# A change to a kernel

A Trainium2 kernel in raw Bass. Each change is traced through the code before it is run; then its result is given, and at the end why.

## The inputs

From the reference program:

~~~python
D_MODEL = 2048
BATCH = 1
SEQ = 256
DEPTH = 1
D_HGRN = D_MODEL // 2
HGRN_HEAD_DIM = 128
HGRN_HEADS = D_HGRN // HGRN_HEAD_DIM
D_CONV = D_MODEL - D_HGRN
D_MIX = D_HGRN + D_CONV
CONV_WIDTH = 3
CHUNK = 64
D_FF = -(-8 * D_MODEL // (3 * 256)) * 256
EPS = 1e-6
SPLIT_SIZES = (D_HGRN, D_HGRN, D_HGRN, D_HGRN, D_HGRN, D_CONV, D_CONV, D_CONV)
D_IN_PROJ = sum(SPLIT_SIZES)
SPLIT_OFFSETS = [int(o) for o in np.cumsum(SPLIT_SIZES)[:-1]]
N_HEADS_MLA = 8
Q_LORA_RANK = 512
KV_LORA_RANK = 512
QK_NOPE_DIM = 128
QK_ROPE_DIM = 64
QK_HEAD_DIM = QK_NOPE_DIM + QK_ROPE_DIM
V_HEAD_DIM = 128
MLA_WIDTH = N_HEADS_MLA * V_HEAD_DIM
N_HEADS_SB = 8
SB_HEAD_DIM = 128
SB_WIDTH = N_HEADS_SB * SB_HEAD_DIM
D_FF_2 = -(-8 * D_MODEL // (3 * 256)) * 256
D_IN = Q_LORA_RANK + KV_LORA_RANK + QK_ROPE_DIM + 3 * SB_WIDTH + 2 * D_MODEL
Q_BLOCK = 128
ROPE_THETA = 10000.0
_drawn_inputs = setup_inputs
def setup_inputs(seed=0):
    out = dict(first_inputs(seed))
    for name, value in second_inputs(seed + 1).items():
        if name != "x":
            out[name + "_2"] = value
    return out
def setup_inputs(seed=0):
    import zlib
    import numpy as np
    out = dict(_drawn_inputs(seed))
    spreads = {}
    factors = {'hgrn_norm_w': 6.934,
     'ffn_norm_w': 4.356,
     'final_norm_w': 2.677,
     'g_norm1_2': 7.138,
     'g_norm2_2': 4.209,
     'g_q_latent_2': 8.0,
     'g_kv_latent_2': 8.0,
     'g_q_head_2': 8.0,
     'g_k_head_2': 8.0}
    for name, (base, spread) in spreads.items():
        noise = np.random.default_rng([zlib.crc32(name.encode()), seed]).standard_normal(out[name].shape)
        drawn = base * np.exp(spread * noise) if base else spread * noise
        out[name] = __import__('jax').numpy.asarray(drawn.astype(out[name].dtype))
    for name, factor in factors.items():
        out[name] = (out[name] * factor).astype(out[name].dtype)
    return out
~~~

## The kernel

This version passes the check below. Parts that the changes do not touch are left out, as marked.

~~~python
from contextlib import ExitStack
from dataclasses import dataclass
import numpy as np
import concourse.bass as bass
from concourse import mybir
P = 128
S = 256
D = 2048
KT = D // P
EPS = 1e-6
BIG = -1.0e30
ALU = mybir.AluOpType
ACT = mybir.ActivationFunctionType
F32 = mybir.dt.float32
F32R = mybir.dt.float32r
I32 = mybir.dt.int32
AX_X = mybir.AxisListType.X
RAW = 4
HL = 4
AHEAD = HL - 1
NSTAT = 320
SKEW = 4
SPARE = 4
WARM = 14
LIFE = 14
KB = 1024
VEC_COLS = (
# ... lines 28 to 31 left out
VEC_AT = {}
NVEC = 0
# ... lines 34 to 36 left out
PARTS = ((0, 6), (6, 11))
ADA_BATCHES = (range(8), range(8, 16), range(16, 20), range(20, 24))
XT_AT = (0, 2, 4, 6, 8, 10, 12, 16)
# ... lines 40 to 51 left out
    def add(kind, arg, name, nb, groups, lhs, kts=None):
        kts = kts or [4 * g + i for g in groups for i in range(4)]
        blocks.append(Block(kind, arg, name, nb, tuple(groups), lhs, tuple(kts), len(blocks)))
    def ffn(f, w_gu, w_dn, lhs):
        for part, (f0, f1) in enumerate(PARTS):
            for j in range(f0, f1):
                add("fgate", (f, j), w_gu, j, range(4), lhs)
                add("fup", (f, j), w_gu, 11 + j, range(4), lhs)
            for j in range(4):
                add("fdown", (f, part, j), w_dn, j, range(f0, f1), "a", list(range(4 * (f1 - f0))))
    at = {"q": 0, "ff": 2, "fb": 4, "i": 6, "gate": 8, "b": 10, "c": 12, "h": 14}
    for g in range(2):
        for kind in ("q", "ff", "fb", "i", "gate", "c", "h", "b"):
# ... lines 65 to 80 left out
    for i, key in enumerate(("qs", "ks")):
# ... lines 82 to 126 left out
    def start_of(self, *key):
        b = self.at[key]
        return next(c for c, ch in enumerate(self.chunks) if ch[0] is b and ch[1] == 0)
# ... lines 130 to 174 left out
    def end(self, *key):
        return self.last[self.at[key].index, 1] + 1
    def begin(self, *key):
        return self.first[self.at[key].index]
    def buffers(self):
        self.buf, self.after, ring = {}, {}, []
# ... lines 181 to 208 left out
    def unit_free(self, u):
        if u in self.ada_base:
            return self.ada_base[u] + 1
        return self.split_at[self.last_chunk[u]] + 1
class Dry:
    def __getattr__(self, name):
        def op(*args, **kwargs):
            return self
        return op
class Counts:
    def __init__(self, sem):
        self.sem, self.sems = sem, {}
        self.value, self.n = {}, {}
        self.bank, self.banks = {}, 0
        self.real = False
    def of(self, name):
        if name not in self.sems:
            self.sems[name] = self.sem("s_" + name)
        return self.sems[name]
    def ev(self, name, *key):
        self.n[name] = self.n.get(name, 0) + 1
        if not self.real:
            assert (name,) + key not in self.value, (name, key)
            self.value[(name,) + key] = self.n[name]
        return self.of(name), 1
    def on(self, name, *key):
        if not self.real:
            return self.of(name), 1
        return self.of(name), self.value[(name,) + key]
    def again(self):
        self.real, self.n, self.banks = True, {}, 0
def two_block_kernel(nc, a, out):
    ctx = ExitStack()
    with ctx:
        def sem(name):
            return ctx.enter_context(nc.semaphore(name))
        pl = Plan({n: v.shape[0] for n, v in a.items()})
        bk = Counts(sem)
        ev, on = bk.ev, bk.on
        top = [nc.sbuf_base + (-nc.sbuf_base) % 64]
        def nbytes(shape):
            return int(np.prod(shape[1:])) * 4
        def at(name, shape, dt, offset):
            assert offset + nbytes(shape) <= nc.sbuf_usable_end, (name, offset)
            return nc.alloc_sbuf_tensor_at(name, shape, dt, offset=offset)
        def take(n):
            o = top[0]
            top[0] += n + (-n) % 64
            return o
        def new(name, shape, dt=F32):
            return at(name, shape, dt, take(nbytes(shape)))
# ... lines 260 to 264 left out
        hH = new("hH", [P, KT, S], F32R)
        hL = new("hL", [P, KT, S], F32R)
# ... lines 267 to 275 left out
        adaF = new("adaF", [P, 96])
        posi = new("posi", [P, 2], I32)
        freq = new("freq", [P, 32])
        T, TR = [], []
# ... lines 280 to 284 left out
        AD = [at(f"adacc{i}", [P, 512], F32, ada_at + 2 * KB * i) for i in range(2)]
# ... lines 286 to 293 left out
        TA = new("TA", [P, 2048])
        TB = new("TB", [P, 1024])
        ST = new("ST", [P, 2, 4, P])
        sx_at = top[0]
        SX = new("SX", [P, 2, 4, P])
        KC = at("KC", [P, 1024], F32, sx_at)
        Vv = new("Vv", [P, 2, 512])
        Gg = new("Gg", [P, 2, 512])
        U = new("U", [P, 4, S + 2])
# ... lines 303 to 308 left out
        for i, kt in enumerate((20, 0, 4, 8)[:SPARE]):
# ... lines 310 to 314 left out
        AUX = [new("aux", [P, 512]), T[4]] + AD
# ... lines 316 to 334 left out
        NS = [at(f"square{m}", [P, 512], F32, ya_at + 2 * KB * m) for m in range(2)]
# ... lines 336 to 341 left out
        banks = [ctx.enter_context(nc.psum_tensor(f"bank{i}", [P, 512], F32)) for i in range(8)]
# ... lines 343 to 345 left out
        def visit(v):
            return sem_visit, v + 1
        def acc(b, m):
            return banks[2 * (b.index % 2) + m]
        def summed(b, m):
            return acc(b, m)[:, :].rearrange("p (a b) -> p b a", b=2)
        def plain(t):
            return t.rearrange("p (b a) -> p b a", b=2)
        def acc_free(b, m):
            return sem_acc[2 * (b.index % 2) + m], 1
        def acc_read(b, m):
            return sem_acc[2 * (b.index % 2) + m], pl.acc_n[b.index, m] + 1
        def next_bank(e, *key):
            n = bk.banks
            bk.banks += 1
            bk.bank[key] = n
            if n >= 4:
                e.wait_ge(sem_side[n % 4], n // 4)
            return banks[4 + n % 4]
        def side(*key):
            return banks[4 + bk.bank.get(key, 0) % 4]
        def side_free(*key):
            return sem_side[bk.bank.get(key, 0) % 4], 1
        def side_read(*key):
            n = bk.bank.get(key, 0) if not bk.real else bk.bank[key]
            return sem_side[n % 4], n // 4 + 1
        def raw_here(u):
            return sem_raw[u % RAW], 16 * (u // RAW + 1)
# ... lines 374 to 381 left out
        def vc(name, i=0, n=1):
            return vec[:, VEC_AT[name] + i:VEC_AT[name] + i + n]
        stat_n = [0]
        def cols(n):
            b = stat_n[0]
            stat_n[0] += n
            assert stat_n[0] <= NSTAT
            return b
        def sc(b, n=1):
            return stat[:, b:b + n]
# ... lines 392 to 402 left out
        def f(ap):
            return ap.bitcast(F32)
        def v4(t):
            return t[:, :].rearrange("p (a b) -> p a b", a=4)
        def v8(t):
            return t[:, :].rearrange("p (a b) -> p a b", a=8)
        def tok_half(t3, m):
            return t3.rearrange("p (a b) -> p a b", a=4)[:, :, P * m:P * m + P]
        def pair_ap(t, base, n, h):
            ap = t[:, :, :]
            return bass.AP(tensor=ap.tensor, offset=ap.offset + base,
                           ap=[list(ap.ap[0]), [2 * h, n // (2 * h)], [1024 + h, 2], [1, h]])
        def narrow(t, side_by_side, lo):
            if not side_by_side:
                return t.rearrange("p (k n) -> p k n", n=64)
            return t.rearrange("p a b -> p (a b)").rearrange("p (k h n) -> p k h n", h=2, n=64)[:, :, lo, :]
        SQ = T + AD[:1]
        def ev_tmp(b, m):
            return T[2 * (b.index % 2) + m]
        def ffn_tmp(j, m):
            return T[2 * (j % 2) + m]
        H0 = [pl.end("fb", g) + 6 for g in range(2)]
        SELECT = pl.begin("ff", 0) + 9
# ... lines 426 to 431 left out
        SK = pl.skew
        SLOTS = len(pl.visits) + 4
        blocks = pl.blocks
        def live(s):
            for b in blocks:
                t = s - pl.last[b.index, 1] - 1
                if 0 <= t < LIFE:
                    yield b, t
        def late0(b):
            return 5 if b.index == 0 else 0
        def hlev(u):
            lev = (u - 3) // 3 - 1
            return lev if u % 3 == 0 and -1 <= lev <= 6 else None
        EVT = ("q", "h", "b")
        def ada_part(js):
            i = ADA_BATCHES.index(js)
            whole = kpe[:, :, :].rearrange("p a b -> p (a b)") if i == 0 else late_part[:, :]
            return whole[:, 64 * (i == 3):64 * (i == 3) + 16 * len(js)]
        def tensor_program(e):
            def turn(o, i, n=P):
                return e.transpose(o, i, ident[0:n, 0:n])
            def turn_tokens(b, m, key):
                t, o = ev_tmp(b, m), next_bank(e, *key)
                for k in range(4):
                    ins = turn(o[:, P * k:P * k + P], t[:, P * k:P * k + P])
                ins.then_inc(*ev("pe_turn", *key))
            def turn_pair(src, k0, key):
                o = next_bank(e, *key)
                for i in range(2):
                    for m in range(2):
                        ins = turn(o[:, P * (2 * i + m):P * (2 * i + m) + P], src(m)[:, P * (k0 + i):P * (k0 + i) + P])
                ins.then_inc(*ev("pe_turn", *key))
# ... lines 464 to 550 left out
            def values(h, v, key, t, done):
                s = T[4 + h % 3]
                if t == 4:
                    e.wait_ge(*done)
                    o = next_bank(e, key, h, "turn")
                    for k in range(3):
                        ins = turn(o[:, P * k:P * k + P], s[:, P * k:P * k + P])
                    ins.then_inc(*ev("pe_head", key, h, "turn"))
                elif t == 6:
                    e.wait_ge(*side_read(key, h, "turn"))
                    o, sl = next_bank(e, key, h, "y"), slice(P * h, P * h + P)
                    e.matmul(o[:, 0:S], v[:, 0, sl], s[:, 0:S], start=True, stop=False)
                    e.matmul(o[:, P:S], v[:, 1, sl], s[:, S:384], start=False, stop=True).then_inc(
                        *ev("pe_head", key, h, "y"))
            def mla_head(h, t):
                if t == 0:
                    if h == 0:
                        e.wait_ge(*side_read("rope", "k", 1))
                        e.wait_ge(*side_read("rope", "q", 1))
                    o = next_bank(e, "mla", h, "score")
                    for lo, hi, qa, ke in ((0, 128, 0, 128), (128, 384, 128, 256)):
                        e.matmul(o[:, lo:hi], qn[:, h, qa:qa + P], kn[:, h, 0:ke], start=True, stop=False)
                        ins = e.matmul(o[:, lo:hi], qr[:, h, qa:qa + P], kr[:, h // 2, 0:ke], start=False, stop=True)
                    ins.then_inc(*ev("pe_head", "mla", h, "score"))
                else:
                    values(h, vm, "mla", t, on("dve_head", "mla", h, "p"))
            def sb_head(h, t):
                if t == 0:
                    if h == 0:
                        e.wait_ge(*side_read(pl.at["heads", "ks", 1].index, 1))
                    o = next_bank(e, "sb", h, "score")
                    e.matmul(o[:, 0:P], qs[:, h, 0:P], ks[:, h, 0:P], start=True, stop=True)
                    e.matmul(o[:, P:384], qs[:, h, P:S], ks[:, h, :], start=True, stop=True).then_inc(
                        *ev("pe_head", "sb", h, "score"))
                else:
                    values(h, vs, "sb", t, on("dve_head", "sb", h, "p"))
            def side_work(s):
# ... lines 588 to 617 left out
                        mla_head(h, s - MLA0 - 3 * h)
                    if s - SB0 - 3 * h in (0, 4, 6):
                        sb_head(h, s - SB0 - 3 * h)
                for w, v0 in enumerate(SK):
                    if s == v0 + 7:
                        norm_first(w, 0, 0)
                        norm_first(w, 0, 1)
                for part in (2, 5):
                    j = (s - GT0[part] - 1) // 2
                    if (s - GT0[part] - 1) % 2 == 0 and 0 <= j < 4:
                        e.wait_ge(*on("dve_gt", part, j, "lo"))
                        tb = 0 if part == 2 else 5
                        o = next_bank(e, "gt", part, j)
                        e.matmul(o[:, :], ones_r[:, :], TR[tb][:, :], start=True, stop=False)
                        e.matmul(o[:, :], ones_r[:, :], TR[tb + 1][:, :], start=False, stop=True).then_inc(
                            *ev("pe_gt", part, j))
            def norm_first(w, m, p):
                y, c0 = T[2 * m + p // 2], S * (p % 2)
                if p % 2 == 0:
                    e.wait_ge(*(on("act_norm", w, m, "y1") if p else on("dve_norm", w, m, "y0")))
                o = next_bank(e, "norm", w, m, p)
                turn(o[:, 0:P], y[:, c0:c0 + P])
                turn(o[:, P:S], y[:, c0 + P:c0 + S]).then_inc(*ev("pe_norm", w, m, p))
            def norm_rest(w, j, p):
                if p == 0:
                    e.wait_ge(*on("act_norm", w, j, "rest"))
                    e.wait_ge(*on("dve_norm", w, j, "rest"))
                o = next_bank(e, "norm", w, j, p)
                for i in range(2):
                    for m in range(2):
                        c0 = S * p + P * i
                        ins = turn(o[:, P * (2 * i + m):P * (2 * i + m) + P], T[2 * (j - 2) + m][:, c0:c0 + P])
                ins.then_inc(*ev("pe_norm", w, j, p))
            def amid(v):
                for w, v0 in enumerate(SK):
                    k = v - v0
                    if k == 7:
                        norm_first(w, 0, 2)
                        norm_first(w, 0, 3)
                    elif k in (11, 12):
                        norm_first(w, 1, 2 * (k - 11))
                        norm_first(w, 1, 2 * (k - 11) + 1)
                    elif 14 <= k <= 17:
                        norm_rest(w, 2 + (k - 14) // 2, (k - 14) % 2)
            def left_here(b, i, ci, m):
                kt = b.kts[2 * ci + i]
                if b.index == 0:
                    if m == 0:
                        e.wait_ge(*on("dve_h1", kt))
                elif b.kind == "out" and b.arg == (0,) and i == 0 and m == 0:
                    if kt < 8:
                        e.wait_ge(*side_read("hturn", kt // 4, kt % 4 // 2))
                    elif kt % 4 == 0:
                        e.wait_ge(*on("dve_conv", kt // 4 - 2, "lo", 1))
                elif b.kind == "fgate" and b.arg == (1, 0) and i == 0 and m == 0:
                    e.wait_ge(*side_read(pl.at["out", kt // 4].index, kt % 4 // 2))
                elif b.kind == "fdown" and b.arg[2] == 0 and i == 0 and kt % 4 == 0 and m == 0:
                    up = pl.at["fup", b.arg[0], PARTS[b.arg[1]][0] + kt // 4].index
                    e.wait_ge(*side_read(up, 0))
                    e.wait_ge(*side_read(up, 1))
                elif (b.kind == "latent" and b.arg == (0,) or b.kind == "fgate" and b.arg == (2, 0)) and i == 0:
                    w = 0 if b.kind == "latent" else 1
                    if kt < 8:
                        e.wait_ge(*on("dve_norm", w, m, kt // 2, "lo"))
                    elif m == 0:
                        e.wait_ge(*on("dve_norm", w, kt // 4, kt % 4 // 2, "lo"))
                elif (b.kind == "uqr" or b.kind == "nope" and b.arg == ("k", 0)) and i == 0 and m == 0:
                    e.wait_ge(*side_read(pl.at["latent", 0 if b.kind == "uqr" else 1].index, ci))
                elif b.kind == "mla" and b.arg == (0,) and i == 0 and m == 0:
                    e.wait_ge(*on("dve_ya", ci))
                elif b.kind == "sb" and b.arg == (0,) and i == 0 and m == 0:
                    e.wait_ge(*side_read("sb", 2 * ci + 1, "y"))
                elif b.kind == "out2" and b.arg == (0,) and i == 0 and m == 0 and kt % 4 == 0:
                    e.wait_ge(*side_read(pl.at["sb", kt // 4].index, 0))
                    e.wait_ge(*side_read(pl.at["sb", kt // 4].index, 1))
            def pairs(w, i):
                return w[:, i, :].rearrange("p (b a) -> p a b", b=2)
            def products(v):
                c, ms, _ = pl.visits[v]
                b, ci, u, hf = pl.chunks[c]
                wh, wl, (xh, xl) = whi[pl.buf[c]], wlo[pl.buf[c]], halves[b.lhs]
# ... lines 699 to 735 left out
        def scalar_program(e):
            def cast(c):
# ... lines 738 to 751 left out
                if b.kind == "kpe":
                    for k, w in enumerate((whi, wlo)):
                        e.copy(narrow(w[i][:, :, :], True, 0), narrow(raw[u % RAW][:, k, :], False, 0)).then_inc(
                            *ev("act_hi", c, k))
                    return
                e.copy(whi[i][:, :, :], raw[u % RAW][:, 2 * hf:2 * hf + 2, :]).then_inc(*ev("act_hi", c, 0))
            def feature(kt):
                if kt in XT_AT:
                    e.wait_ge(sem_xT[XT_AT.index(kt)], 16)
                e.activation(hH[:, kt, :], xT[:, kt, :], ACT.Copy, bias=0.0, scale=vc("attn_norm_w", kt)).then_inc(
                    *ev("act_h1", kt))
            def scaled_high(hi, key, k0, gname):
                o = side(*key)
                e.wait_ge(*on("pe_turn", *key))
                for i in range(2):
                    ins = e.activation(hi[:, k0 + i, :], o[:, S * i:S * i + S], ACT.Copy, bias=0.0, scale=vc(gname, k0 + i))
                ins.then_inc(*ev("act_half", *key))
            def block_side(b, t):
# ... lines 770 to 787 left out
                elif kind in ("q", "h") and t == 2:
                    for m in range(2):
                        e.wait_ge(*on("pe_turn", b.index, m))
                        d = tok_half(qT[:, :], m) if kind == "q" else U[:, :, 1 + P * m:1 + P * m + P]
                        e.copy(d, v4(side(b.index, m))).then_inc(*side_free(b.index, m))
                elif kind in ("ff", "fb") and t in (2, 3):
                    m, z = t - 2, int(kind == "ff")
# ... lines 795 to 821 left out
                elif kind == "fup" and t == 2:
                    f_, j = b.arg
                    k0 = 4 * (j - PARTS[j >= 6][0])
                    for m in range(2):
                        e.wait_ge(*on("pe_turn", b.index, m))
                        e.copy(aH[:, k0:k0 + 4, P * m:P * m + P], v4(side(b.index, m))).then_inc(
                            *ev("act_half", b.index, m))
                elif kind == "fdown" and b.arg[:2] == (1, 1) and b.arg[2] < 3 and t == 1:
# ... lines 830 to 902 left out
                elif kind == "heads" and t == 2:
                    d, n = (qs if b.arg[0] == "qs" else ks), b.arg[1]
                    for m in range(2):
                        e.wait_ge(*on("pe_turn", b.index, m))
                        e.copy(d[:, 4 * n:4 * n + 4, P * m:P * m + P], v4(side(b.index, m))).then_inc(
                            *side_free(b.index, m))
                elif kind == "gl" and t == (3 if b.arg[0] == 3 else 0):
# ... lines 910 to 918 left out
                elif kind == "sb" and t in (2, 3):
                    m, j = t - 2, b.arg[0]
                    e.wait_ge(*on("pe_turn", b.index, m))
                    e.copy(hH[:, 4 * j:4 * j + 4, P * m:P * m + P], v4(side(b.index, m))).then_inc(
                        *ev("act_half", b.index, m))
                elif kind == "out2" and b.arg[0] < 3 and t == 1:
# ... lines 925 to 929 left out
            def hgrn(g, u):
                lev = hlev(u)
                if lev == -1:
                    for m in range(2):
                        e.wait_ge(*on("pe_hgrn", g, -1, m))
                        e.copy(ST[:, m, :, :], v4(side("lev", g, -1, m))).then_inc(*side_free("lev", g, -1, m))
                elif u == 4:
                    e.copy(KC[:, :], pair_ap(Kx, 0, 1024, 1)).then_inc(*ev("act_kc", g, 0))
# ... lines 938 to 942 left out
                elif u in (27, 28):
                    z = u - 27
                    e.wait_ge(*on("pe_sx", g, z))
                    e.copy(SX[:, z, :, :], v4(side("sx", g, z))).then_inc(*side_free("sx", g, z))
                elif u in (29, 30):
                    m = u - 29
                    e.wait_ge(*on("pe_hout", g, m))
                    e.activation(T[m][:, :], side("hout", g, m)[:, :], ACT.Square, bias=0.0, scale=1.0).then_inc(
                        *ev("act_sq", "hout", g, m))
                elif u in (35, 36):
                    scaled_high(mH, ("hturn", g, u - 35), 4 * g + 2 * (u - 35), "hgrn_norm_w")
            def mla_head(h, t):
                s, k = T[4 + h % 3], b_mx[h % 3]
                if t == 1:
                    e.wait_ge(*on("dve_head", "mla", h, "max"))
                    e.activation(s[:, 0:P], s[:, 0:P], ACT.Exp, bias=sc(k), scale=1.0, accum_out=sc(k + 2))
                    e.activation(s[:, P:384], s[:, P:384], ACT.Exp, bias=sc(k + 1), scale=1.0,
                                 accum_out=sc(k + 3)).then_inc(*ev("act_head", "mla", h, "exp"))
                elif t == 6:
                    e.wait_ge(*on("pe_head", "mla", h, "y"))
                    e.copy(ya[:, h, :], side("mla", h, "y")[:, 0:S]).then_inc(*side_free("mla", h, "y"))
            def sb_head(h, t):
                s, l = T[4 + h % 3][:, 0:384], T[h % 2][:, 0:384]
                if t == 1:
                    e.wait_ge(*side_read("sb", h, "score"))
                    e.activation(l, s, ACT.Sigmoid, bias=0.0, scale=-1.0).then_inc(*ev("act_head", "sb", h, "l"))
                    e.activation(s, s, ACT.Sigmoid, bias=0.0, scale=1.0).then_inc(*ev("act_head", "sb", h, "beta"))
                elif t == 6:
                    e.wait_ge(*on("pe_head", "sb", h, "y"))
                    e.copy(ybH[:, h, :], side("sb", h, "y")[:, 0:S]).then_inc(*ev("act_half", "sb", h))
            def turned_weights(key, h):
                e.wait_ge(*on("pe_head", key, h, "turn"))
                e.copy(T[4 + h % 3][:, 0:384], side(key, h, "turn")[:, 0:384]).then_inc(*side_free(key, h, "turn"))
            def side_work(s):
                for b, t in live(s):
# ... lines 978 to 1022 left out
                for part in (2, 5):
                    j = (s - GT0[part] - 1) // 2
                    if (s - GT0[part] - 1) % 2 == 0 and 0 <= j < 4:
                        e.wait_ge(*on("pe_gt", part, j))
                        e.copy(gtB[:, 512 * j:512 * j + 512], side("gt", part, j)[:, :]).then_inc(
                            *side_free("gt", part, j))
                for w, v0 in enumerate(SK):
                    boundary(w, s - v0)
                    if w == 0 and 18 <= s - v0 < 22:
                        for m in range(2):
                            o = x[:, m, 512 * (s - v0 - 18):512 * (s - v0 - 18) + 512]
                            if s - v0 == 18:
                                e.wait_ge(*on("pool_pow", "r3", m))
                                e.wait_ge(*on("dve_norm", 0, 3, "rest"))
                                e.wait_ge(*on("act_norm", 0, 3, "rest"))
                            ins = e.activation(o, o, ACT.Copy, bias=0.0, scale=sc(b_r3 + m))
                        if s - v0 == 21:
                            ins.then_inc(*ev("act_x2"))
            def boundary(w, k):
                b = pl.at["fdown", 1, 1, 3] if w == 0 else pl.at["out2", 3]
                b_r, b_A, sh = ((b_r34, b_A1, 0), (b_r5, b_A2, 48))[w]
                def squares(m):
                    o, xs = acc(b, m)[:, :], x[:, m, 1536:2048]
                    if w == 0:
                        e.wait_ge(*on("dve_fin", 3, m, "s"))
                        e.activation(o, T[5 + m][:, :], ACT.Square, bias=0.0, scale=1.0, accum_out=sc(b_ss + 8 * m + 3)).then_inc(
                            *ev("act_fin", 3, m))
                        e.wait_ge(*on("dve_fin", 3, m, "x"))
                        e.wait_ge(*on("act_fin", 3, m))
                        e.activation(o, xs, ACT.Square, bias=0.0, scale=1.0, accum_out=sc(b_ss + 8 * m + 7)).then_inc(
                            *acc_free(b, m))
                    else:
                        e.wait_ge(*on("dve_x4", 3, m))
                        e.activation(o, xs, ACT.Square, bias=0.0, scale=1.0, accum_out=sc(b_ss + 8 * m + 3)).then_inc(
                            *acc_free(b, m))
                def y1(m):
                    e.wait_ge(*on("pool_pow", "norm", w, m))
                    e.activation(T[2 * m + 1][:, :], x[:, m, 512:1024], ACT.Copy, bias=0.0, scale=sc(b_r + m)).then_inc(
                        *ev("act_norm", w, m, "y1"))
                def shifted(key, aux, k0, n):
                    o = side("norm", w, *key)
                    e.wait_ge(*on("pe_norm", w, *key))
                    for i in range(2):
                        sl = slice(n * i, n * i + n)
                        ins = e.activation(aux[:, sl], o[:, sl], ACT.Identity, bias=adaF[:, sh + k0 + i:sh + k0 + i + 1],
                                           scale=sc(b_A + k0 + i))
                    ins.then_inc(*side_free("norm", w, *key))
                def rest_y(j):
                    if j == 3:
                        e.wait_ge(*on("pe_norm", w, 1, 3))
                    e.activation(T[2 * (j - 2)][:, :], x[:, 0, 512 * j:512 * j + 512], ACT.Copy, bias=0.0,
                                 scale=sc(b_r)).then_inc(*ev("act_norm", w, j, "rest"))
                if k == 4:
                    squares(0)
                    y1(0)
                elif k == 7:
                    shifted((0, 0), AUX[0], 0, P)
                    shifted((0, 1), AUX[1], 2, P)
                    shifted((0, 2), AUX[2], 4, P)
                    shifted((0, 3), AUX[3], 6, P)
                elif k == 8:
                    squares(1)
                    y1(1)
                elif k == 12:
                    for p in range(4):
                        e.wait_ge(*on("dve_norm", w, 0, p, "lo"))
                        shifted((1, p), AUX[p], 2 * p, P)
                    rest_y(2)
                elif 14 <= k < 18:
                    j, p = 2 + (k - 14) // 2, (k - 14) % 2
                    e.wait_ge(*on("dve_norm", w, 1, k - 14, "lo"))
                    shifted((j, p), AUX[k - 14], 4 * j + 2 * p, S)
                    if k == 14:
                        rest_y(3)
            e.dma_start(vec[:, :], a["vec"]).then_inc(sem_vec, 16)
            e.wait_ge(*on("dve_half"))
            e.activation(sc(b_warm), sc(b_half), ACT.Copy, bias=0.0, scale=1.0)
            e.wait_ge(sem_vec, 16)
            feature(0)
            for c in range(AHEAD):
                cast(c)
                for kt in ((3,), (4, 5), (6, 7))[c]:
                    feature(kt)
            for s in range(SLOTS):
                side_work(s)
# ... lines 1108 to 1113 left out
        def vector_program(e):
            def low(c):
                b, ci, u, hf = pl.chunks[c]
                i = pl.buf[c]
                if c == 0:
                    for k in range(2):
                        e.wait_ge(*on("act_hi", 0, k))
                        e.tensor_tensor(wlo[i][:, k:k + 1, :], raw[0][:, k:k + 1, :], f(whi[i][:, k:k + 1, :]),
                                        ALU.subtract).then_inc(*ev("dve_lo", 0, k))
                        feature(1 + k)
                    return
# ... lines 1125 to 1132 left out
                e.tensor_tensor(wlo[i][:, :, :], raw[u % RAW][:, 2 * hf:2 * hf + 2, :], f(whi[i][:, :, :]),
                                ALU.subtract).then_inc(*ev("dve_lo", c, 0))
            def feature(kt):
                e.wait_ge(*on("act_h1", kt))
                e.scalar_tensor_tensor(hL[:, kt, :], xT[:, kt, :], vc("attn_norm_w", kt), f(hH[:, kt, :]), ALU.mult,
                                       ALU.subtract).then_inc(*ev("dve_h1", kt))
            def scaled_low(hi, lo, key, k0, gname):
                o = side(*key)
                e.wait_ge(*on("act_half", *key))
                for i in range(2):
                    ins = e.scalar_tensor_tensor(lo[:, k0 + i, :], o[:, S * i:S * i + S], vc(gname, k0 + i),
                                                 f(hi[:, k0 + i, :]), ALU.mult, ALU.subtract)
                ins.then_inc(*side_free(*key))
            def mean(key, o, n, div):
                e.tensor_scalar(sc(o, n), sc(o, n), 1.0 / div, EPS, ALU.mult, ALU.add).then_inc(*ev("dve_mean", *key))
            def small(s):
                lbs, z, om = vc("lb_fwd", 0, 16), sc(b_e, 16), sc(b_om, 16)
                if s == 4:
                    e.wait_ge(sem_vec, 16)
                    e.tensor_tensor(z, lbs, lbs, ALU.subtract).then_inc(*ev("dve_small", "zero"))
                elif s == 11:
                    e.wait_ge(*on("act_small", "exp"))
# ... lines 1155 to 1157 left out
                    e.wait_ge(*on("dve_small", "soft"))
                    e.tensor_tensor(sc(b_lb, 16), z, z, ALU.subtract).then_inc(*ev("dve_small", "lb"))
                    e.wait_ge(*on("dve_small", "lb"))
                    e.tensor_scalar(om, sc(b_lb, 16), -1.0, 1.0, ALU.mult, ALU.add).then_inc(*ev("dve_small", "om"))
# ... lines 1162 to 1172 left out
            def squares_of_x(s):
                def add(o, i, name):
                    e.tensor_tensor(o, o, i, ALU.add).then_inc(*ev("dve_x0", name))
# ... lines 1176 to 1194 left out
                elif s == 11:
                    e.wait_ge(*on("pe_x0"))
                    e.tensor_copy(sc(b_r1, 2), side("x0")[:, 0:2]).then_inc(*side_free("x0"))
                    e.wait_ge(*side_read("x0"))
                    mean(("r1",), b_r1, 2, D)
            def block_side(b, t):
# ... lines 1201 to 1243 left out
                elif kind == "b" and t == 2:
                    g = b.arg[0]
                    for m in range(2):
                        e.wait_ge(*on("pe_turn", b.index, m))
                        e.wait_ge(*on("dve_conv", g, m, 3, 2))
                        e.tensor_tensor(v4(T[5 + m]), v4(T[5 + m]), v4(side(b.index, m)), ALU.mult).then_inc(
                            *side_free(b.index, m))
                elif kind == "b" and t == 4:
# ... lines 1252 to 1417 left out
            def final_norm(b, m):
                j = b.arg[2]
                d, s, sl = x[:, m, 512 * j:512 * j + 512], T[5 + m][:, :], slice(512 * j, 512 * j + 512)
                e.tensor_tensor(plain(s), plain(d), summed(b, m), ALU.add).then_inc(*ev("dve_fin", j, m, "s"))
                e.wait_ge(*on("dve_fin", j, m, "s"))
                e.tensor_tensor(d, s, fwB[:, sl], ALU.mult).then_inc(*ev("dve_fin", j, m, "x"))
# ... lines 1424 to 1437 left out
            def rotate(o, src, aux, m, heads, key):
                def part(ap, i):
                    return ap[:, :, 32 * i:32 * i + 32]
                if key == ("k", 0):
                    e.wait_ge(*on("dve_rope", "tables"))
                for i in range(2):
                    sn = sind[:, m, 32 * i:32 * i + 32].unsqueeze(1).to_broadcast([P, heads, 32])
                    e.tensor_tensor(part(aux, i), part(src, 1 - i), sn, ALU.mult)
                e.tensor_tensor(o, src, cosd[:, m, :].unsqueeze(1).to_broadcast([P, heads, 64]), ALU.mult).then_inc(
                    *ev("dve_rope", key, "cos"))
                e.wait_ge(*on("dve_rope", key, "cos"))
                e.tensor_tensor(o, o, aux, ALU.add).then_inc(*ev("dve_rope", key, "done"))
            def rope_tables(k):
                A, K = T[5][:, 0:P], T[6][:, 0:P]
# ... lines 1452 to 1538 left out
            def carry(g, lev, t4, z, half, tz, name):
                h, n2, cur = 1 << lev, 512 >> lev, (TA, TB)[lev % 2]
                tv = cur[:, 0:2048 >> lev].rearrange("p (z n two) -> p z n two", z=2, two=2)
                o = t4[:, z, :].rearrange("p (n two i) -> p n two i", two=2, i=h)[:, :, half, :]
                d = tv[:, tz, :, 1 - half].unsqueeze(2).to_broadcast([P, n2, h])
                if lev:
                    e.wait_ge(*on("dve_hgrn", g, lev - 1, name))
                elif t4 is Qx:
                    e.wait_ge(*on("dve_hgrn", g, "q", z))
                e.tensor_tensor(o, o, d, ALU.mult).then_inc(*ev("dve_hgrn", g, lev, name))
            def pick(g, lev, m):
                e.wait_ge(*on("pe_hgrn", g, lev, m))
                if lev == 0:
                    e.wait_ge(*side_read("lev", g, -1, m))
                    e.wait_ge(sem_late, 32)
                mk = msk[:, lev, :].unsqueeze(1).to_broadcast([P, 4, P])
                e.copy_predicated(ST[:, m, :, :], mk, v4(side("lev", g, lev, m))).then_inc(*side_free("lev", g, lev, m))
            def ada_tiles(s):
                for v, j, g, k in pl.ada_ops.get(s, ()):
# ... lines 1558 to 1593 left out
            def gate_tiles(part, j):
# ... lines 1595 to 1597 left out
                if j == 0:
                    e.wait_ge(*on("dve_ada", 8 if part == 2 else 20, "done"))
                e.tensor_copy(hi, g).then_inc(*ev("dve_gt", part, j, "gh"))
                e.wait_ge(*on("dve_gt", part, j, "gh"))
                e.tensor_tensor(lo, g, f(hi), ALU.subtract).then_inc(*ev("dve_gt", part, j, "gl"))
                for i, c4 in enumerate((hi, lo)):
                    if i:
# ... lines 1605 to 1610 left out
            def mla_head(h, t):
                s, k = T[4 + h % 3], b_mx[h % 3]
                if t == 0:
# ... lines 1614 to 1621 left out
                    e.wait_ge(*on("dve_head", "mla", h, "m"))
                    e.tensor_scalar(sc(k, 2), sc(k, 2), -1.0, None, ALU.mult).then_inc(*ev("dve_head", "mla", h, "max"))
                elif t == 2:
                    e.wait_ge(*on("act_head", "mla", h, "exp"))
                    e.reciprocal(sc(k + 4, 2), sc(k + 2, 2)).then_inc(*ev("dve_head", "mla", h, "inv"))
                    e.wait_ge(*on("dve_head", "mla", h, "inv"))
                    e.tensor_scalar(s[:, 0:P], s[:, 0:P], sc(k + 4), None, ALU.mult)
                    e.tensor_scalar(s[:, P:384], s[:, P:384], sc(k + 5), None, ALU.mult).then_inc(
                        *ev("dve_head", "mla", h, "p"))
            def sb_head(h, t):
# ... lines 1632 to 1636 left out
                elif t == 2:
                    e.wait_ge(*on("act_head", "sb", h, "l"))
                    for lo, hi in ((0, P), (P, 384)):
                        o, i = c[:, lo:hi - 1][:, ::-1], l[:, lo + 1:hi][:, ::-1]
                        one = f(ones_r[:, 0:1]).to_broadcast([P, hi - lo - 1])
                        e.tensor_tensor_scan(o, one, i, 1.0, ALU.mult, ALU.mult).then_inc(
                            *ev("dve_head", "sb", h, "tail", lo))
                elif t == 3:
                    e.wait_ge(*on("act_head", "sb", h, "beta"))
                    for lo, hi in ((0, P), (P, 384)):
                        e.wait_ge(*on("dve_head", "sb", h, "tail", lo))
                        ins = e.tensor_tensor(s[:, lo:hi - 1], s[:, lo:hi - 1], c[:, lo:hi - 1], ALU.mult)
                    ins.then_inc(*ev("dve_head", "sb", h, "p"))
                elif t == 7:
                    e.wait_ge(*on("act_half", "sb", h))
                    e.tensor_tensor(ybL[:, h, :], side("sb", h, "y")[:, 0:S], f(ybH[:, h, :]), ALU.subtract).then_inc(
                        *side_free("sb", h, "y"))
            def boundary(w, k):
                b = pl.at["fdown", 1, 1, 3] if w == 0 else pl.at["out2", 3]
                b_r, b_A, sh = ((b_r34, b_A1, 0), (b_r5, b_A2, 48))[w]
                def add(m):
                    e.wait_ge(*visit(pl.last[b.index, m]))
                    if w == 0:
                        final_norm(b, m)
                    else:
                        gated_add(b, 2, 3, m)
                def scale(m):
                    e.wait_ge(*acc_read(b, m))
                    if w == 1:
                        e.tensor_reduce(sc(b_r5 + m), sc(b_ss + 8 * m, 4), AX_X, ALU.add).then_inc(
                            *ev("dve_norm", w, m, "sum"))
                        e.wait_ge(*on("dve_norm", w, m, "sum"))
                        mean(("norm", 1, m), b_r5 + m, 1, D)
                        return
                    S0, S1, r = sc(b_mm + 2 * m), sc(b_mm + 2 * m + 1), sc(b_r34 + m)
                    e.tensor_reduce(sc(b_mm + 2 * m, 2), sc(b_ss + 8 * m, 8).rearrange("p (a b) -> p a b", a=2), AX_X,
                                    ALU.add).then_inc(*ev("dve_norm", w, m, "sum"))
                    e.wait_ge(*on("dve_norm", w, m, "sum"))
                    e.tensor_scalar(r, S0, EPS / D, EPS * EPS, ALU.mult, ALU.add).then_inc(*ev("dve_norm", w, m, "eps"))
                    e.wait_ge(*on("dve_norm", w, m, "eps"))
                    e.scalar_tensor_tensor(r, S1, 1.0 / D, r, ALU.mult, ALU.add).then_inc(*ev("dve_mean", "norm", 0, m))
                    e.tensor_scalar(sc(b_r3 + m), S0, 1.0 / D, EPS, ALU.mult, ALU.add).then_inc(*ev("dve_mean", "r3", m))
                def y0(m):
                    e.wait_ge(*on("pool_pow", "norm", w, m))
                    e.tensor_scalar(T[2 * m][:, :], x[:, m, 0:512], sc(b_r + m), None, ALU.mult).then_inc(
                        *ev("dve_norm", w, m, "y0"))
                def halved(key, aux, k0, tl, n):
                    z = aux[:, 0:2 * n].rearrange("p (a b) -> p a b", a=2)
                    hi, lo = hH[:, k0:k0 + 2, tl], hL[:, k0:k0 + 2, tl]
                    e.wait_ge(*side_read("norm", w, *key))
                    e.tensor_copy(hi, z).then_inc(*ev("dve_norm", w, *key, "hi"))
                    e.wait_ge(*on("dve_norm", w, *key, "hi"))
                    e.tensor_tensor(lo, z, f(hi), ALU.subtract).then_inc(*ev("dve_norm", w, *key, "lo"))
                def piece(m, p):
                    halved((m, p), AUX[p], 2 * p, slice(P * m, P * m + P), P)
                def rest_y(j):
                    if j == 3:
                        e.wait_ge(*on("pe_norm", w, 1, 3))
                    e.tensor_scalar(T[2 * (j - 2) + 1][:, :], x[:, 1, 512 * j:512 * j + 512], sc(b_r + 1), None,
                                    ALU.mult).then_inc(*ev("dve_norm", w, j, "rest"))
                if k == -10:
                    gname, at_ = (("g_norm1", 16), ("g_norm2", 64))[w]
                    e.wait_ge(*on("dve_ada", 16 if w else 0, "done"))
                    e.scalar_tensor_tensor(sc(b_A, 16), adaF[:, at_:at_ + 16], 1.0, vc(gname, 0, 16), ALU.add,
                                           ALU.mult).then_inc(*ev("dve_norm", w, "A"))
                elif k == 4:
                    add(0)
                    scale(0)
                    y0(0)
                elif k == 7:
                    piece(0, 0)
                    piece(0, 1)
                elif k == 8:
                    add(1)
                    piece(0, 2)
                    piece(0, 3)
                    scale(1)
                    y0(1)
                elif k == 12:
                    for p in range(4):
                        piece(1, p)
                    rest_y(2)
                elif 14 <= k < 18:
                    j, p = 2 + (k - 14) // 2, (k - 14) % 2
                    halved((j, p), AUX[k - 14], 4 * j + 2 * p, slice(0, S), S)
                    if k == 14:
                        rest_y(3)
            def side_work(s):
                squares_of_x(s)
                small(s)
                for b, t in live(s):
                    block_side(b, t)
                for g in range(2):
                    if 0 <= s - H0[g] < 40:
                        hgrn(g, s - H0[g])
                if 0 <= s - ROPE0 < 8:
                    rope_tables(s - ROPE0)
                for m in range(2):
# ... lines 1735 to 1751 left out
                if 1 <= s - SPLIT0 < 5:
                    i = s - SPLIT0 - 1
                    sl = slice(2 * i, 2 * i + 2)
                    e.wait_ge(*on("act_half", "ya", i))
                    e.tensor_tensor(yaL[:, sl, :], ya[:, sl, :], f(yaH[:, sl, :]), ALU.subtract).then_inc(
                        *ev("dve_ya", i))
                for part in (2, 5):
# ... lines 1759 to 1788 left out
            def power(o, i, n, *key):
                e.wait_ge(*on("dve_mean", *key))
                e.tensor_tensor(sc(o, n), sc(i, n), sc(b_half, n), ALU.pow).then_inc(*ev("pool_pow", *key))
# ... lines 1792 to 1810 left out
        def sync_program(e):
            def load_xT(i):
                sl = slice(XT_AT[i], XT_AT[i + 1])
                e.dma_start(xT[:, sl, :], a["xT"][:, sl, :]).then_inc(sem_xT[i], 16)
            def now_and_then(u, s):
# ... lines 1816 to 1827 left out
                elif u == after(pl.begin("fgate", 1, 1) + 2):
                    e.wait_ge(*visit(pl.begin("fgate", 1, 1)))
                    e.dma_start(fwB[:, :], a["final_norm_w"].partition_broadcast(P)).then_inc(sem_fw, 16)
                elif u == after(SK[0] + 18):
                    e.wait_ge(*visit(SK[0] + 16))
                    e.dma_start(amask[:, :, :].rearrange("p a b -> p (a b)"), a["amask"]).then_inc(sem_am, 16)
            def after(s):
                return next(u for u in range(RAW, len(pl.units)) if pl.unit_free(u - RAW) >= s)
# ... lines 1836 to 1873 left out
            def _(e):
                tensor_program(e)
            @block.scalar
            def _(e):
                scalar_program(e)
            @block.vector
            def _(e):
                vector_program(e)
            @block.gpsimd
            def _(e):
                gpsimd_program(e)
            @block.sync
            def _(e):
                sync_program(e)
NBLOCKS = {"w_in": 16, "w_out": 4, "w_gu": 22, "w_down": 4, "w_ada": 24, "w_in2a": 2, "w_in2b": 14, "w_kpe": 1,
           "w_uq": 3, "w_ukv": 4, "w_mla": 4, "w_sb": 4, "w_out2": 4, "w_gu2": 22, "w_down2": 4}
def kernel(**inputs):
    import concourse.bacc as _bacc
    from concourse.bass_utils import run_bass_kernel_spmd as _run
    arrays = layout(inputs)
    nc = _bacc.Bacc("TRN2", target_bir_lowering=False, num_devices=1)
    out = declare(nc, arrays)
    two_block_kernel(nc, *out)
    r = _run(nc, [{f"in_{n}_dram": v for n, v in arrays.items()}], core_ids=[0])
    return r.results[0]["out_0_dram"]
def declare(nc, arrays):
    a = {}
    for name, v in arrays.items():
        a[name] = nc.dram_tensor(f"in_{name}_dram", v.shape, mybir.dt.from_np(v.dtype), kind="ExternalInput").ap()
    a["x"] = a["x"].rearrange("(m p) d -> p m d", p=P)
    o = nc.dram_tensor("out_0_dram", (1, S, D), F32, kind="ExternalOutput").ap()
    return a, o.rearrange("o (m p) d -> p (o m) d", p=P)
def layout(inputs):
    i = {k: np.asarray(v) for k, v in inputs.items()}
    def units(w):
        k, n = w.shape
        u = w.reshape(k // 512, 4, P, n // 512, 512).transpose(3, 0, 2, 1, 4)
        return np.ascontiguousarray(u).reshape(-1, P, 2048)
    def feat(v):
        return np.ascontiguousarray(v.reshape(-1, P).T)
# ... lines 1914 to 1960 left out
~~~

## The check

Each version is built for the chip and then run in the instruction-level simulator with its race detector on. The run must end, and the outputs must be finite and agree with the reference within bounds. A version can fail by a data race, a semaphore race, a deadlock, NaN or inf, wrong values, a read of memory that it has not written, or a refusal by the build. The simulator fills memory that was never written with NaN and refuses most reads of bytes that still belong to an earlier tile.

## Change 1, to the kernel above

~~~diff
--- before.py
+++ after.py
@@ -633,8 +633,10 @@
                             *ev("pe_gt", part, j))
             def norm_first(w, m, p):
                 y, c0 = T[2 * m + p // 2], S * (p % 2)
-                if p % 2 == 0:
-                    e.wait_ge(*(on("act_norm", w, m, "y1") if p else on("dve_norm", w, m, "y0")))
+                if p < 2:
+                    e.wait_ge(*on("dve_norm", w, m, "y0", p))
+                elif p == 2:
+                    e.wait_ge(*on("act_norm", w, m, "y1"))
                 o = next_bank(e, "norm", w, m, p)
                 turn(o[:, 0:P], y[:, c0:c0 + P])
                 turn(o[:, P:S], y[:, c0 + P:c0 + S]).then_inc(*ev("pe_norm", w, m, p))
@@ -675,9 +677,12 @@
                     up = pl.at["fup", b.arg[0], PARTS[b.arg[1]][0] + kt // 4].index
                     e.wait_ge(*side_read(up, 0))
                     e.wait_ge(*side_read(up, 1))
-                elif (b.kind == "latent" and b.arg == (0,) or b.kind == "fgate" and b.arg == (2, 0)) and i == 0:
+                elif (b.kind == "latent" and b.arg == (0,) or b.kind == "fgate" and b.arg == (2, 0)) and (
+                        i == 0 or (kt, m) == (1, 1)):
                     w = 0 if b.kind == "latent" else 1
-                    if kt < 8:
+                    if (kt, m) == (0, 1):
+                        e.wait_ge(*on("dve_norm", w, "one", "lo"))
+                    elif kt < 8:
                         e.wait_ge(*on("dve_norm", w, m, kt // 2, "lo"))
                     elif m == 0:
                         e.wait_ge(*on("dve_norm", w, kt // 4, kt % 4 // 2, "lo"))
@@ -1059,10 +1064,10 @@
                     e.wait_ge(*on("pool_pow", "norm", w, m))
                     e.activation(T[2 * m + 1][:, :], x[:, m, 512:1024], ACT.Copy, bias=0.0, scale=sc(b_r + m)).then_inc(
                         *ev("act_norm", w, m, "y1"))
-                def shifted(key, aux, k0, n):
+                def shifted(key, aux, k0, n, second=False):
                     o = side("norm", w, *key)
                     e.wait_ge(*on("pe_norm", w, *key))
-                    for i in range(2):
+                    for i in range(int(second), 2):
                         sl = slice(n * i, n * i + n)
                         ins = e.activation(aux[:, sl], o[:, sl], ACT.Identity, bias=adaF[:, sh + k0 + i:sh + k0 + i + 1],
                                            scale=sc(b_A + k0 + i))
@@ -1086,7 +1091,11 @@
                 elif k == 12:
                     for p in range(4):
                         e.wait_ge(*on("dve_norm", w, 0, p, "lo"))
-                        shifted((1, p), AUX[p], 2 * p, P)
+                        if p == 0:
+                            e.wait_ge(*on("pe_norm", w, 1, 0))
+                            e.activation(AUX[0][:, 0:P], side("norm", w, 1, 0)[:, 0:P], ACT.Identity,
+                                         bias=adaF[:, sh:sh + 1], scale=sc(b_A)).then_inc(*ev("act_norm", w, "one"))
+                        shifted((1, p), AUX[p], 2 * p, P, p == 0)
                     rest_y(2)
                 elif 14 <= k < 18:
                     j, p = 2 + (k - 14) // 2, (k - 14) % 2
@@ -1678,8 +1687,10 @@
                     e.tensor_scalar(sc(b_r3 + m), S0, 1.0 / D, EPS, ALU.mult, ALU.add).then_inc(*ev("dve_mean", "r3", m))
                 def y0(m):
                     e.wait_ge(*on("pool_pow", "norm", w, m))
-                    e.tensor_scalar(T[2 * m][:, :], x[:, m, 0:512], sc(b_r + m), None, ALU.mult).then_inc(
-                        *ev("dve_norm", w, m, "y0"))
+                    for i in range(2):
+                        sl = slice(S * i, S * i + S)
+                        e.tensor_scalar(T[2 * m][:, sl], x[:, m, sl], sc(b_r + m), None, ALU.mult).then_inc(
+                            *ev("dve_norm", w, m, "y0", i))
                 def halved(key, aux, k0, tl, n):
                     z = aux[:, 0:2 * n].rearrange("p (a b) -> p a b", a=2)
                     hi, lo = hH[:, k0:k0 + 2, tl], hL[:, k0:k0 + 2, tl]
@@ -1713,7 +1724,17 @@
                     scale(1)
                     y0(1)
                 elif k == 12:
-                    for p in range(4):
+                    hi, lo = hH[:, 0, P:S], hL[:, 0, P:S]
+                    e.wait_ge(*on("act_norm", w, "one"))
+                    e.tensor_copy(hi, AUX[0][:, 0:P]).then_inc(*ev("dve_norm", w, "one", "hi"))
+                    e.wait_ge(*on("dve_norm", w, "one", "hi"))
+                    e.tensor_tensor(lo, AUX[0][:, 0:P], f(hi), ALU.subtract).then_inc(*ev("dve_norm", w, "one", "lo"))
+                    hi, lo = hH[:, 1, P:S], hL[:, 1, P:S]
+                    e.wait_ge(*side_read("norm", w, 1, 0))
+                    e.tensor_copy(hi, AUX[0][:, P:S]).then_inc(*ev("dve_norm", w, 1, 0, "hi"))
+                    e.wait_ge(*on("dve_norm", w, 1, 0, "hi"))
+                    e.tensor_tensor(lo, AUX[0][:, P:S], f(hi), ALU.subtract).then_inc(*ev("dve_norm", w, 1, 0, "lo"))
+                    for p in range(1, 4):
                         piece(1, p)
                     rest_y(2)
                 elif 14 <= k < 18:
~~~

### Trace

1. Hunks in order.
 - `norm_first`: the PE waits for p = 0 and p = 1 become `"y0", p`; p = 2 keeps `"y1"`.
 - `left_here`: for block `latent 0` and `fgate (2, 0)`, the wait at (kt, m) = (0, 1) becomes `"one", "lo"`, and (1, 1) gets a wait at i = 1.
 - `shifted`: a `second` flag starts the loop at i = 1.
 - Scalar k == 12: a separate activation fills `AUX[0][:, 0:P]` and increments `s_act_norm`.
 - `y0`: one [P, 512] scale becomes two of 256 columns with two increments.
 - Vector k == 12: `piece(1, 0)` becomes two copy and subtract pairs on `hH`/`hL` kt 0 and 1, tokens 128 to 255.

2. The `y0` split. i = 0 writes `T[2 * m][:, 0:256]` from `x[:, m, 0:256]`; i = 1 writes columns 256 to 511. `norm_first` p = 0 has `c0 = 0` and reads 0:128 and 128:256; p = 1 has `c0 = 256` and reads 256:512. Does either transpose read a half not yet waited for? p = 0 waits for `"y0", 0` and p = 1 for `"y0", 1`, so each read is covered. p = 2 and p = 3 read `T[2 * m + 1]`, written whole by scalar `y1` before its increment; p = 3 follows p = 2's wait on the in-order PE stream. Closed.

3. Are the new event names consistent? `ev("dve_norm", w, m, "y0", i)` and `on("dve_norm", w, m, "y0", p)` give the same tuple. The old tuple without an index is no longer made; its only printed reader was `norm_first`, which the diff changes. New names `(w, "one", "hi")`, `(w, "one", "lo")` and `("act_norm", w, "one")` occur once per w, so the uniqueness assert in `ev` holds. Later values of `s_dve_norm` shift, but `on` takes them from the dry run's table. All printed increments of `s_dve_norm` come from the vector program and those of `s_act_norm` from the scalar program; the Trainium skill's TensorE page gives both engines strict FIFO queues, so a count names one instruction. No second engine can meet these waits.

4. Reuse of `T` after the split. Scalar `rest_y(2)` at k = 12 writes all of `T[0]`. Is the second half of `y0(0)` ordered before it, and the reading transposes too? Scalar has waited for `pe_norm` of (1, 0) and later pieces; PE issued (0, 0) and (0, 1) before those, after waits on both halves. `T[2]` is written by scalar `rest_y(3)` after `pe_norm, w, 1, 3`, which follows (1, 1) and its wait on `y0(1)` half 1. Closed.

5. Scalar at k == 12, p = 0. Order: wait `dve_norm, w, 0, 0, "lo"`; wait `pe_norm, w, 1, 0`; activation from bank columns 0:128 into `AUX[0][:, 0:128]`, bias `adaF[:, sh]`, scale `sc(b_A)`; increment `act_norm`. Then `shifted((1, 0), AUX[0], 0, P, True)` runs only i = 1: columns 128:256, bias `adaF[:, sh + 1]`, scale `sc(b_A + 1)`, with `side_free`. Those are the operands the old i = 0 and i = 1 had. Can the bank be released while the first activation reads it? The release is on the second activation, later in the same FIFO, and the count per bank stays one. `ins` is bound because range(1, 2) has one trip. For p = 1 to 3, `p == 0` is False, so both trips run. The m = 0 calls and the `14 <= k < 18` calls use the default False.

6. Is the old `AUX[0]` content still in use when the first activation overwrites it? Its readers are vector's copy and subtract of (0, 0), the last of which increments `(w, 0, 0, "lo")`. That wait stands before the new activation. Closed.

7. Vector at k == 12. First pair: wait `act_norm, w, "one"`, copy `AUX[0][:, 0:P]` to `hH[:, 0, P:S]`, wait for its own `"hi"`, subtract to `hL[:, 0, P:S]`, increment `"one", "lo"`. Second pair: wait `side_read("norm", w, 1, 0)`, copy `AUX[0][:, P:S]` (128:256) to `hH[:, 1, P:S]`, wait, subtract, increment `(w, 1, 0, "lo")`. Shapes are [128, 128] on both sides and in SBUF, starting at partition 0, so no two-quadrant case. Old `halved` used `z` of [P, 2, 128] over the same columns, so the element mapping agrees. The vector page warns that a same-engine read after write needs a semaphore; both `hi` waits are present.

8. Could scalar write columns 128:256 while vector reads 0:128? They are disjoint bytes of SBUF. Could vector's early write into `hH` kt 0 overtake an older matmul read? `act_norm, w, "one"` follows `pe_norm, w, 1, 0`, the same PE point that the old `side_read` proved; the early write rests on no weaker PE progress than before, and (1, 0)'s transposes are behind the older matmuls in program order.

9. Later overwrite of `AUX[0]` at k = 14, by `shifted((2, 0), AUX[0], 8, S)`. It waits for `dve_norm, w, 1, 0, "lo"`, now the last of the four instructions; `"one", "lo"` has a smaller count. Both readers are finished. Closed.

10. `left_here` by hand. `kts` from `add` are runs of four, so a pair at chunk ci is (even, odd). (kt, m) = (0, 0): wait `(w, 0, 0, "lo")`, as before, covering kt 0 and 1. (0, 1), i = 0: `"one", "lo"`, which covers `hH`/`hL` kt 0 tokens 128:256. (1, 1), i = 1: kt < 8, so `(w, 1, 0, "lo")`. (2, 1): `(w, 1, 1, "lo")`. (8, 0) goes to the third branch with group 2; unchanged. The widened condition lets in only (1, 1).

11. Does `products` call `left_here` for i = 1 and m = 1 before that matmul? Its lines are left out. Printed evidence: block 0 waits for every kt without an i test, so i = 1 is called there, and the `i == 0` branch reads m = 1. The place of the call for the pair (1, 1) is not printed, a small residual risk.

12. Cycles. PE at k = 11 needs vector k = 8; scalar and vector k = 12 need PE (1, 0) and vector (0, p). Vector's new wait needs scalar's first activation, whose waits are vector's own k = 7 work and PE's k = 11 work. PE's (0, 1) wait needs less than before. No cycle appears.

13. Weighing: no fault was found on the printed lines. The riskiest new access is the PE read of kt 1, m = 1 after only `"one", "lo"` was awaited at kt 0; it is closed by the wait on `(w, 1, 0, "lo")` at `(kt, m) == (1, 1)`, given the call for i = 1. The forecast is that the version passes.

Verdict before the run: it passes the check (chance of passing: 90 in 100).

### Result

The version passed the check. It also gave the right result on a Trainium2 chip.

## Why change 1 passed

A near version failed with a data race:

~~~text
PsumBankConflict: PSUM bank conflict (core 0): Activation READ(bank6) and the earlier PE WRITE(bank6) both use PSUM bank 6, partitions 0-31, and nothing orders them: the earlier instruction is PE instruction #5530 and engine Activation is only synchronized with PE instructions through #5529.
Prior Instruction I-6468 :  PE Matmult out=[dt.float32@bank6_set+128:[[512, 128], [1, 128]]] in=[dt.float32@ident_64_set:[[128, 128], [1, 128]], dt.float32@tmp2_80_set+128:[[512, 128], [1, 128]]] start_tensor_calc=True stop_tensor_calc=True is_transpose=True tile_size=(128, 128) tile_position=(0, 0)  update:S[s_pe_norm]++1
[cut]
~~~

From that version to this one:

~~~diff
--- before.py
+++ after.py
@@ -639,7 +639,5 @@
                     e.wait_ge(*on("act_norm", w, m, "y1"))
                 o = next_bank(e, "norm", w, m, p)
-                ins = turn(o[:, 0:P], y[:, c0:c0 + P])
-                if (m, p) == (1, 0):
-                    ins.then_inc(*ev("pe_norm", w, "one"))
+                turn(o[:, 0:P], y[:, c0:c0 + P])
                 turn(o[:, P:S], y[:, c0 + P:c0 + S]).then_inc(*ev("pe_norm", w, m, p))
             def norm_rest(w, j, p):
@@ -1095,5 +1093,5 @@
                         e.wait_ge(*on("dve_norm", w, 0, p, "lo"))
                         if p == 0:
-                            e.wait_ge(*on("pe_norm", w, "one"))
+                            e.wait_ge(*on("pe_norm", w, 1, 0))
                             e.activation(AUX[0][:, 0:P], side("norm", w, 1, 0)[:, 0:P], ACT.Identity,
                                          bias=adaF[:, sh:sh + 1], scale=sc(b_A)).then_inc(*ev("act_norm", w, "one"))
~~~

The place most easily broken is the new activation that reads `side("norm", w, 1, 0)[:, 0:P]` alone. One bank holds both transposes of piece (1, 0): `turn(o[:, 0:P], ...)` and `turn(o[:, P:S], ...)`. Only the second carries `.then_inc(*ev("pe_norm", w, m, p))`, and the activation waits on `on("pe_norm", w, 1, 0)`, so both PE writes to the bank are complete before ScalarE touches it.

The near version incremented `"one"` after the first transpose and let the activation go on that. Its message shows the result: an Activation read of bank6 against a PE write of `bank6_set+128`, a transpose with `update:S[s_pe_norm]++1`. That is the second `turn`, into columns 128 on, PE instruction #5530, while Activation was synchronized only through #5529, the first. Columns are disjoint, yet the check counts the bank.

The rule is in the message and in the Trainium skill's PSUM page: accesses of two engines to one bank and quadrant collide whatever the address, hence guard by bank. The finer split on SBUF is sound, because `AUX[0]` halves are distinct bytes, and `"one", "lo"` and `(w, 1, 0, "lo")` follow the subtracts that PE needs.

The trace in hindsight. The forecast was right. Step 5 holds the deciding wait, `pe_norm, w, 1, 0`, but asks only whether the bank is released early; it never states that this wait also covers the second transpose's write to the same bank. Step 8 argues disjoint bytes for SBUF alone. Step 10's "`kts` from `add` are runs of four" holds for the default groups and for the list that `fdown` passes, `range(24)` or `range(20)`; the `add` call of `latent` is not printed, so for that block the pairs are assumed. Step 11 rested on left-out `products`; the pass settles that doubt for the simulator, and the chip run gave the right result.

To carry over. When a consumer's wait is split so that it reads part of a PSUM bank early, check that every TensorE write to that bank and quadrant is complete before the read, even where the columns are disjoint.
